# A change to a kernel

A Trainium2 kernel in Tile. Each change is traced through the code before it is run; then its result is given, and at the end why.

## The inputs

From the reference program:

~~~python
D_MODEL = 1024
BATCH = 1
SEQ = 2048
DEPTH = 1
PLE_DIM = 256
MIX_WIDTH = D_MODEL
HEAD_DIM = 64
ATT_WIDTH = MIX_WIDTH // 2
N_ATT_HEADS = ATT_WIDTH // HEAD_DIM
SG_WIDTH = MIX_WIDTH - ATT_WIDTH
N_SG_GROUPS = 8
SG_GROUP_DIM = SG_WIDTH // N_SG_GROUPS
CHUNK = 128
Q_BLOCK = 128
D_FF = 4 * D_MODEL
IN_PROJ_WIDTH = 3 * ATT_WIDTH + N_ATT_HEADS + 2 * SG_WIDTH
EPS = 1e-6
kernel_name = "hybrid_fox_gmlp_sandwich_ple"
_drawn_inputs = setup_inputs
def setup_inputs(seed: int = 0) -> dict:
    key = jax.random.key(seed)
    ks = jax.random.split(key, 24)
    n = jax.random.normal
    f32 = jnp.float32
    def gain(k, shape):
        return 1.0 + 0.05 * n(k, shape, f32)
    x = n(ks[0], (BATCH, SEQ, D_MODEL), f32)
    p = n(ks[1], (DEPTH, BATCH, SEQ, PLE_DIM), f32)
    w_in = n(ks[2], (DEPTH, D_MODEL, IN_PROJ_WIDTH), f32) * D_MODEL ** -0.5
    f_bias = (jnp.linspace(1.0, 5.0, N_ATT_HEADS, dtype=f32)[None, :]
              + 0.1 * n(ks[3], (DEPTH, N_ATT_HEADS), f32))
    sg_ln_g = gain(ks[4], (DEPTH, SG_WIDTH))
    sg_ln_b = 0.02 * n(ks[5], (DEPTH, SG_WIDTH), f32)
    sg_w = n(ks[6], (DEPTH, N_SG_GROUPS, CHUNK, CHUNK), f32) * CHUNK ** -0.5
    sg_b = 1.0 + 0.02 * n(ks[7], (DEPTH, N_SG_GROUPS, CHUNK), f32)
    att_out_g = gain(ks[8], (DEPTH, ATT_WIDTH))
    sg_out_g = gain(ks[9], (DEPTH, SG_WIDTH))
    w_out = n(ks[10], (DEPTH, MIX_WIDTH, D_MODEL), f32) * MIX_WIDTH ** -0.5
    pre_mix_g = gain(ks[11], (DEPTH, D_MODEL))
    post_mix_g = gain(ks[12], (DEPTH, D_MODEL))
    pre_ffn_g = gain(ks[13], (DEPTH, D_MODEL))
    post_ffn_g = gain(ks[14], (DEPTH, D_MODEL))
    w_ff1 = n(ks[15], (DEPTH, D_MODEL, D_FF), f32) * D_MODEL ** -0.5
    w_ff2 = n(ks[16], (DEPTH, D_FF, D_MODEL), f32) * D_FF ** -0.5
    ple_w = n(ks[17], (DEPTH, PLE_DIM, D_MODEL), f32) * PLE_DIM ** -0.5
    ple_gate_w = n(ks[18], (DEPTH, D_MODEL, D_MODEL), f32) * D_MODEL ** -0.5
    ple_gate_b = 0.02 * n(ks[19], (DEPTH, D_MODEL), f32)
    return {"x": x, "p": p, "w_in": w_in, "f_bias": f_bias,
            "sg_ln_g": sg_ln_g, "sg_ln_b": sg_ln_b, "sg_w": sg_w, "sg_b": sg_b,
            "att_out_g": att_out_g, "sg_out_g": sg_out_g, "w_out": w_out,
            "pre_mix_g": pre_mix_g, "post_mix_g": post_mix_g,
            "pre_ffn_g": pre_ffn_g, "post_ffn_g": post_ffn_g,
            "w_ff1": w_ff1, "w_ff2": w_ff2,
            "ple_w": ple_w, "ple_gate_w": ple_gate_w, "ple_gate_b": ple_gate_b}
def setup_inputs(seed=0):
    import zlib
    import numpy as np
    out = dict(_drawn_inputs(seed))
    spreads = {}
    factors = {'sg_ln_g': 25.573, 'sg_ln_b': 59.997, 'sg_b': 45.445, 'ple_gate_b': 29.08}
    for name, (base, spread) in spreads.items():
        noise = np.random.default_rng([zlib.crc32(name.encode()), seed]).standard_normal(out[name].shape)
        drawn = base * np.exp(spread * noise) if base else spread * noise
        out[name] = __import__('jax').numpy.asarray(drawn.astype(out[name].dtype))
    for name, factor in factors.items():
        out[name] = (out[name] * factor).astype(out[name].dtype)
    return out
~~~

## The kernel

This version passes the check below. Parts that the changes do not touch are left out, as marked.

~~~python
from contextlib import ExitStack
import concourse.bass as bass
import concourse.tile as tile
from concourse import mybir
from concourse.masks import make_identity
from concourse._compat import with_exitstack
F32 = mybir.dt.float32
F32R = mybir.dt.float32r
AF = mybir.ActivationFunctionType
ALU = mybir.AluOpType
AX = mybir.AxisListType
PSUM = bass.MemoryType.PSUM
DRAM = bass.MemoryType.DRAM
P = 128
S = 2048
D = 1024
H = 8
HD = 64
AW = 512
FF = 4096
PLE = 256
NT = S // P
TB = 512
NB = S // TB
KC = D // P
EPS = 1e-6
NEG = -1e30
@with_exitstack
def trunk(ctx, tc, x, p, w_in, f_bias, sg_ln_g, sg_ln_b, sg_w, sg_b, att_out_g, sg_out_g,
# ... lines 30 to 32 left out
    def pool(stack, name, bufs=1, space=None, side="left"):
        kw = {} if space is None else {"space": space}
        return stack.enter_context(tc.tile_pool(name=name, bufs=bufs, side=side, reuse_waits="tile", **kw))
    sc, ve, po, pe, sy = nc.scalar, nc.vector, nc.gpsimd, nc.tensor, nc.sync
# ... lines 37 to 39 left out
    dram = ctx.enter_context(tc.tile_pool(name="dram", bufs=1, space=DRAM))
    qS = dram.tile([H, P + 2, S], F32, name="qS")
    kS = dram.tile([H, P + 2, S], F32, name="kS")
    vS = dram.tile([H, P, NT, P], F32, name="vS")
    ysS = dram.tile([P, NT, 4, 2, P], F32, name="ysS")
    attS = dram.tile([S, AW], F32, name="attS")
    hS = dram.tile([S, D], F32, name="hS")
    yS = dram.tile([S, D], F32, name="yS")
    cS = dram.tile([KC, P, S], F32, name="cS")
    jS = dram.tile([7, 2, P, 2, 512], F32, name="jS")
    hidS = dram.tile([FF // P, P, S], F32, name="hidS")
    const = ctx.enter_context(tc.tile_pool(name="const", bufs=1))
    ident = const.tile([P, P], F32, name="ident")
    make_identity(nc, ident)
    mhalf = const.tile([P, 8], F32, name="mhalf")
    ve.memset(mhalf, -0.5)
    hr_all = const.tile([P, NT], F32, name="hr_all")
    mix_stack = ExitStack()
    const1 = mix_stack.enter_context(tc.tile_pool(name="const1", bufs=1))
    widep = mix_stack.enter_context(tc.tile_pool(name="widep", bufs=1))
    c_all = const1.tile([P, NT, H], F32, name="c_all")
    c0_all = const1.tile([P, NB, H], F32, name="c0_all")
    dmask_r = const1.tile([P, P], F32R, name="dmask")
# ... lines 63 to 66 left out
    ident_r = const1.tile([P, P], F32R, name="ident_r")
    ve.tensor_copy(ident_r, ident)
    def bcast(pool, name, v, n):
        t = pool.tile([P, n], F32, name=name)
        sy.dma_start(t, v[0].partition_broadcast(P))
        return t
    def per_part(pool, name, v, n):
        t = pool.tile([P, n], F32, name=name)
        sy.dma_start(t, v[0].rearrange("(k p) -> p k", p=P))
        return t
    def split(dst, src, hi="pool", lo="dve"):
        if hi == "pool":
            po.tensor_scalar(dst[:, 0], src, 1.0, 0.0, ALU.mult, ALU.add)
        elif hi == "act":
            sc.copy(dst[:, 0], src)
        else:
            ve.tensor_copy(dst[:, 0], src)
        e = {"dve": ve, "pool": po}[lo]
        e.tensor_tensor(dst[:, 1], src, dst[:, 0].bitcast(F32), ALU.subtract)
    def mm3(ps, l, r, first, last):
        pe.matmul(ps, l[0], r[0], start=first, stop=False)
        pe.matmul(ps, l[0], r[1], start=False, stop=False)
        pe.matmul(ps, l[1], r[0], start=False, stop=last)
    def rstd_of(pool, ss, n, width, name="rstd"):
        r = pool.tile([P, n], F32, name=name)
        ve.tensor_scalar(r, ss, 1.0 / width, EPS, ALU.mult, ALU.add)
        po.tensor_tensor(r, r, mhalf[:, :n], ALU.pow)
        return r
    def evac_split(dst, ps, scale, lo_out=None):
        sc.activation(dst[:, 0], ps, AF.Copy, scale=scale)
        ve.scalar_tensor_tensor(dst[:, 1], ps, scale, dst[:, 0].bitcast(F32), ALU.mult, ALU.subtract)
# ... lines 98 to 101 left out
    pM = pool(pmph, "pM", 2, PSUM)
    NKM = 2
    KM = [mst.tile([P, TB], F32R, name=f"KM{e}") for e in range(NKM)]
    QM = [mst.tile([P, TB], F32R, name=f"QM{e}") for e in range(2)]
# ... lines 106 to 109 left out
    def maxima(b):
        bs = slice(b * TB, (b + 1) * TB)
        def rows(h, mh):
            ps = pM.tile([P, 512], F32, name="pM")
            pe.transpose(ps[:8, :P], mh.rearrange("p a b -> p (a b)").bitcast(F32), ident)
            mr = msm.tile([8, P], F32, name="mr", bufs=1)
            sc.copy(mr, ps[:8, :P])
            for l in range(2):
                sy.dma_start(qS[h, P + l, bs].rearrange("(t i) -> t i", i=P), mr[4 * l:4 * l + 4])
        last = None
        ps = pM.tile([P, 512], F32, name="pM")
# ... lines 121 to 123 left out
        for h in range(H):
            q = QM[h % 2]
            sy.dma_start(q[:HD].bitcast(F32), qS[h, :HD, bs])
            mx = msm.tile([P, 4, 6], F32, name="mx")
            po.memset(mx, NEG)
            for c in range(b + 1):
# ... lines 130 to 133 left out
                for tt in range(4):
                    w = TB if c < b else P * (tt + 1)
                    ps = pM.tile([P, 512], F32, name="pM")
# ... lines 137 to 147 left out
            m = msm.tile([P, 4], F32, name="m")
            ve.tensor_reduce(m, mx, AX.X, ALU.max)
            ve.tensor_scalar(m, m, -1.0, c0_all[:, b, h:h + 1], ALU.mult, ALU.subtract)
            mh = msm.tile([P, 2, 4], F32R, name="mh")
# ... lines 152 to 157 left out
    def m_units(b):
        return H * (4 * (b + 1) + 1) + 1
    def put_v(b, tt, ps, st):
        evac_split(st, ps, 1.0)
        for hl in range(2):
            sy.dma_start(vS[:, :, 4 * b + tt, hl * HD:(hl + 1) * HD].rearrange("h p d -> p h d"),
                         st[:, hl].bitcast(F32).rearrange("p (h d) -> p h d", d=HD))
    class Filler:
        def __init__(self, gen, parts, ticks):
            self.gen, self.rate, self.due, self.left = gen, parts / max(1, ticks), 0.0, parts
        def tick(self):
            self.due += self.rate
            while self.due >= 1.0 and self.left:
                self.due -= 1.0
                self.left -= 1
                next(self.gen, None)
        def drain(self):
            for _ in self.gen:
                pass
    wide = [widep.tile([P, 2, 512], F32R, name=f"wide{e}") for e in range(16)]
    with ExitStack() as ph:
# ... lines 179 to 189 left out
        W_HI, W_LO = "act", "pool"
        g_pre = cst.tile([P, KC], F32, name="g_pre")
        g_sgo = cst.tile([P, 4], F32, name="g_sgo")
        fb = cst.tile([P, H], F32, name="fb")
        lng = cst.tile([P, AW], F32, name="lng")
        lnb = cst.tile([P, AW], F32, name="lnb")
        sgb = cst.tile([P, H], F32, name="sgb")
        ones = cst.tile([P, P], F32, name="ones")
        upper = cst.tile([P, P], F32, name="upper")
        sgwT = cst.tile([P, H, 2, P], F32R, name="sgwT")
        csum = cst.tile([P, NB + 1, H], F32, name="csum")
        def prep_consts():
            sy.dma_start(g_pre, pre_mix_g[0].rearrange("(k p) -> p k", p=P))
            sy.dma_start(fb, f_bias[0].partition_broadcast(P))
            sy.dma_start(g_sgo, sg_out_g[0].rearrange("(k p) -> p k", p=P))
            sy.dma_start(lng, sg_ln_g[0].partition_broadcast(P))
            sy.dma_start(lnb, sg_ln_b[0].partition_broadcast(P))
            sy.dma_start(sgb, sg_b[0].rearrange("g t -> t g"))
            ve.memset(csum[:, 0], 0.0)
            ve.memset(ones, 1.0)
            po.affine_select(out=upper, in_=ones, pattern=[[1, P]], compare_op=ALU.is_ge, fill=0.0,
                             base=0, channel_multiplier=-1)
        def prep_sgw():
            for g0 in (0, 4):
                ps = ptp.tile([P, 4, P], F32, name="tp")
                for g in range(4):
                    wn = wk.tile([P, P], F32, name="sgwn")
                    sy.dma_start(wn, sg_w[0, g0 + g])
                    po.affine_select(out=wn, in_=wn, pattern=[[-1, P]], compare_op=ALU.is_ge, fill=0.0,
                                     base=0, channel_multiplier=1)
                    pe.transpose(ps[:, g], wn, ident)
                sc.copy(sgwT[:, g0:g0 + 4, 0], ps)
                ve.tensor_tensor(sgwT[:, g0:g0 + 4, 1], ps, sgwT[:, g0:g0 + 4, 0].bitcast(F32), ALU.subtract)
        def x_load(b):
            st = {"xs": [], "ss": small.tile([P, 4, 2], F32, name="xss")}
            for tt in range(4):
                xt = xin.tile([P, D], F32, name="xt")
                r0 = b * TB + tt * P
                sy.dma_start(xt, x[r0:r0 + P])
                st["xs"].append(xt)
            return st
        def x_norm(st, parts):
            ss = st["ss"]
            for t0, t1 in parts:
                for tt in range(t0, t1):
                    for hf in range(2):
                        junk = sg1.tile([P, 512], F32, name="junk")
# ... lines 237 to 242 left out
                    ve.tensor_scalar(st["xs"][tt], st["xs"][tt], r[:, tt - t0:tt - t0 + 1], None, ALU.mult)
        def x_turn(st, b, kc, aT):
            ps = ptp.tile([P, 4, P], F32, name="tp")
            for tt in range(4):
                pe.transpose(ps[:, tt], st["xs"][tt][:, kc * P:(kc + 1) * P], ident)
            a = wide[b % 2 * KC + kc]
            evac_split(a, ps.rearrange("p a b -> p (a b)"), g_pre[:, kc:kc + 1])
            aT.append(a)
        def wgroup(c0, width, places=None):
            ts = []
            for kc in range(KC):
                raw = wrp.tile([P, 512], F32, name="wraw")
                sy.dma_start(raw[:, :width], w_in[kc * P:(kc + 1) * P, c0:c0 + width])
                t = places[kc] if places else wsp.tile([P, 2, 512], F32R, name="wsp")
                split(t[:, :, :width], raw[:, :width], hi=W_HI, lo=W_LO)
                ts.append(t)
            return ts
        GROUPS = ((2224, 344), (1880, 344), (1536, 344), (0, 512), (512, 512), (1024, 512))
        def block(b, aT, hooks, fill):
            ug = sg1.tile([P, 4, AW], F32, name="ug")
            gv = sg1.tile([P, 4, AW], F32, name="gv")
            s1 = small.tile([P, 4, 2], F32, name="s1")
            ss = small.tile([P, 4], F32, name="lnss")
            mu = small.tile([P, 4], F32, name="mu")
            zf = small.tile([P, 4, H], F32, name="zf")
            vn = sg1.tile([P, 2, 4, AW], F32R, name="vn")
            e = small.tile([P, 4, H], F32, name="lse")
            s_ = small.tile([P, 4, H], F32, name="lss")
            s2 = small.tile([P, 4, H], F32, name="lss2")
            pl = small.tile([P, 4, H], F32, name="lpl")
            car = small.tile([P, 5, H], F32, name="car")
            yss = small.tile([P, 4], F32, name="yss")
            ys = gv
            def v2_done(tt, ps):
                sc.activation(gv[:, tt, 168:], ps[:, :344], AF.Gelu_apprx_tanh, accum_out=s1[:, tt, 0:1])
            def uv_done(tt, ps):
                sc.activation(ug[:, tt, 336:], ps[:, :176], AF.Gelu_apprx_tanh)
                sc.activation(gv[:, tt, :168], ps[:, 176:344], AF.Gelu_apprx_tanh, accum_out=s1[:, tt, 1:2])
                ve.tensor_tensor(mu[:, tt:tt + 1], s1[:, tt, 0:1], s1[:, tt, 1:2], ALU.add)
                ve.tensor_scalar(mu[:, tt:tt + 1], mu[:, tt:tt + 1], -1.0 / AW, None, ALU.mult)
                ve.tensor_scalar(gv[:, tt], gv[:, tt], mu[:, tt:tt + 1], None, ALU.add)
                junk = sg1.tile([P, 512], F32, name="junk")
                sc.activation(junk, gv[:, tt], AF.Square, accum_out=ss[:, tt:tt + 1])
            def fu_done(tt, ps):
                ve.tensor_tensor(zf[:, tt], ps[:, :H], fb, ALU.add)
                sc.activation(ug[:, tt, :336], ps[:, H:344], AF.Gelu_apprx_tanh)
            def qk_done(dst, scale):
                def done(pr, ps):
                    st = stg.tile([P, 2, TB], F32R, name="stg")
                    evac_split(st, ps, scale)
                    for hl in range(2):
                        for o in range(2):
                            r0 = (hl if dst is qS else 1 - hl) * HD
                            sy.dma_start(dst[2 * pr + o, r0:r0 + HD, b * TB:(b + 1) * TB],
                                         st[o * HD:(o + 1) * HD, hl].bitcast(F32))
                return done
            def v_done(tt, ps):
                put_v(b, tt, ps, stg.tile([P, 2, TB], F32R, name="stg"))
# ... lines 301 to 319 left out
            def run_sum():
                ps = pmx.tile([P, 512], F32, name="pmx")
                pe.matmul(ps[:, :32], upper, pl.rearrange("p a h -> p (a h)"), start=True, stop=False)
                pe.matmul(ps[:, :32], ones, car[:, 0:4].rearrange("p a h -> p (a h)"), start=False, stop=True)
                ve.tensor_copy(c_all[:, 4 * b:4 * b + 4].rearrange("p a h -> p (a h)"), ps[:, :32])
            def turn_sum():
                ps = pmx.tile([P, 512], F32, name="pmx")
                for tt in range(4):
                    pe.transpose(ps[:H, tt * P:(tt + 1) * P], c_all[:, 4 * b + tt], ident)
                cT = small.tile([H, 2, TB], F32R, name="cT", bufs=1)
                evac_split(cT, ps[:H], -1.0)
                sy.dma_start(kS[:, P:, b * TB:(b + 1) * TB], cT.bitcast(F32))
            def layer_norm():
                r = rstd_of(small, ss, 4, AW, "lnr")
                for tt in range(4):
                    ve.scalar_tensor_tensor(gv[:, tt], gv[:, tt], r[:, tt:tt + 1], lng, ALU.mult, ALU.mult)
                    ve.tensor_tensor(gv[:, tt], gv[:, tt], lnb, ALU.add)
                    split(vn[:, :, tt], gv[:, tt])
            def mix(g2):
                ps = pmx.tile([P, 512], F32, name="pmx")
                for gg in range(2):
                    g = 2 * g2 + gg
                    gs = slice(g * HD, (g + 1) * HD)
                    o = ps[:, gg * 256:(gg + 1) * 256].rearrange("p (a d) -> p a d", d=HD)
                    mm3(o, (sgwT[:, g, 0], sgwT[:, g, 1]), (vn[:, 0, :, gs], vn[:, 1, :, gs]), True, True)
                    ve.scalar_tensor_tensor(ys[:, :, gs], o, sgb[:, g:g + 1], ug[:, :, gs], ALU.add, ALU.mult)
            def y_norm():
                for tt in range(4):
                    junk = sg1.tile([P, 512], F32, name="junk")
                    sc.activation(junk, ys[:, tt], AF.Square, accum_out=yss[:, tt:tt + 1])
                r = rstd_of(small, yss, 4, AW, "yr")
                for tt in range(4):
                    ve.tensor_scalar(ys[:, tt], ys[:, tt], r[:, tt:tt + 1], None, ALU.mult)
            def y_turn(fc):
                ps = ptp.tile([P, 4, P], F32, name="tp")
                for tt in range(4):
                    pe.transpose(ps[:, tt], ys[:, tt, fc * P:(fc + 1) * P], ident)
                st = stg.tile([P, 2, TB], F32R, name="stg")
                evac_split(st, ps.rearrange("p a b -> p (a b)"), g_sgo[:, fc:fc + 1])
                for hl in range(2):
                    sy.dma_start(ysS[:, 4 * b:4 * b + 4, fc, hl], st[:, hl].bitcast(F32).rearrange("p (t i) -> p t i", i=P))
# ... lines 361 to 368 left out
            for gi, (c0, width) in enumerate(GROUPS):
                if gi == 5 and b == NB - 1:
                    break
                for n in range(4):
                    ps = pacc.tile([P, 512], F32, name="pacc")
# ... lines 374 to 394 left out
        for kc in range(KC):
# ... lines 396 to 419 left out
    yp = pool(ph, "yp")
    wsm = pool(ph, "wsm", 2)
    pT = pool(ph, "pT", 1, PSUM)
    pW = pool(ph, "pW", 1, PSUM)
    acs = pool(aph, "acs", side="right")
    small = pool(aph, "small2", 2, side="right")
    pp = pool(aph, "pp", 5, side="right")
    accp = pool(aph, "accp", 2, side="right")
    pS = pool(aph, "pS", 2, PSUM, side="right")
# ... lines 429 to 431 left out
    KCOLS = 2 * S
    NQ = 3
    KA = acs.tile([P, KCOLS], F32R, name="KA")
    KS = acs.tile([P, KCOLS], F32R, name="KS")
    V = acs.tile([P, KCOLS // P, P], F32R, name="V")
    QB = [acs.tile([P, TB], F32R, name=f"QB{e}") for e in range(NQ)]
    QS = [acs.tile([P, TB], F32R, name=f"QS{e}") for e in range(NQ)]
    w_o = [wide[2 * kc:2 * kc + 2] for kc in range(KC)]
    def pad_q(e):
        po.memset(QB[e][HD:].bitcast(F32), 0.0)
    def pad_k(c):
        cs = slice(c * TB, (c + 1) * TB)
        po.memset(KA[HD:, cs].bitcast(F32), 0.0)
        po.memset(KA[HD:HD + 2, cs].bitcast(F32), 1.0)
# ... lines 446 to 449 left out
    def load_wo(n):
        kc, hs = n // 2, slice(n % 2 * 512, (n % 2 + 1) * 512)
        raw = yp.tile([P, 512], F32, name="xt2", bufs=2)
        sy.dma_start(raw, w_out[kc * P:(kc + 1) * P, hs])
        split(w_o[kc][n % 2], raw)
    blk = {}
    def bias_of(b):
        if b in blk:
            return blk[b]
        n = 4 * (b + 1)
        bias = small.tile([P, NT, H], F32, name="bias", bufs=2)
        ve.scalar_tensor_tensor(bias[:, :n], c_all[:, :n], -1.0,
                                c0_all[:, b].unsqueeze(1).broadcast_to([P, n, H]), ALU.mult, ALU.add)
        blk[b] = bias
        return blk[b]
    heads = [(b, h) for h in range(H) for b in range(2)] + [(b, h) for b in range(2, NB) for h in range(H)]
    def slot(k):
        b, h = heads[k]
        n = TB * (b + 1)
        return h % 4 * 2 * TB if b < 2 else KCOLS - n if b == 2 and h % 2 else (h % (KCOLS // n)) * n
    def qset(k):
        return k % NQ
    def load_kv(k):
        b, h = heads[k]
        n0, n = TB if b == 1 else 0, TB * (b + 1)
        k0, k1 = slot(k) + n0, slot(k) + n
        sy.dma_start(KS[:, k0:k1].bitcast(F32), kS[h, :P, n0:n])
        sy.dma_start(KA[:HD, k0:k1].bitcast(F32), kS[h, HD:P, n0:n])
        sy.dma_start(V[:, k0 // P:k1 // P].bitcast(F32), vS[h, :, n0 // P:n // P])
    def load_q(k):
        b, h = heads[k]
        bs = slice(b * TB, (b + 1) * TB)
        e = qset(k)
        sy.dma_start(QS[e][:HD].bitcast(F32), qS[h, :HD, bs])
        sy.dma_start(QS[e][HD:].bitcast(F32), qS[h, :HD, bs])
        sy.dma_start(QB[e][:HD + 2].bitcast(F32), qS[h, HD:, bs])
    accs, outs = {}, {}
    HI_DVE = ((), (), (), (1, 4, 7, 10))
    SUM_DVE = ((), (), (), (2, 5, 8, 11))
    LO_POOL = ((), (), (), ())
    def scores(k, j):
# ... lines 491 to 493 left out
        off = max(0, j - 4 * b) * P
        js = slice(k0 + j * P, k0 + (j + 1) * P)
        ps = pS.tile([P, 512], F32, name="pS")
        pe.matmul(ps[:, off:], KS[:, js], QS[e][:, off:], start=True, stop=False)
        diag = j >= 4 * b
        by_pe = diag and b < MASKB
        pe.matmul(ps[:, off:], KA[:, js], QB[e][:, off:], start=False, stop=not by_pe)
        if by_pe:
            pe.matmul(ps[:, off:off + P], dmask_r, ident_r, start=False, stop=True)
        if j == 0:
            accs[k] = accp.tile([P, TB], F32, name="acc")
        acc = accs[k]
        pr = acc if j == 0 else pp.tile([P, TB], F32, name="pr")
        sc.activation(pr[:, off:], ps[:, off:], AF.Exp, bias=bias_of(b)[:, j, h:h + 1])
        if diag and not by_pe:
            po.affine_select(out=pr[:, off:off + P], in_=pr[:, off:off + P], pattern=[[1, P]],
                             compare_op=ALU.is_ge, fill=0.0, base=0, channel_multiplier=-1)
        hl = pp.tile([P, 2, TB], F32R, name="hl")
        if j % 12 in HI_DVE[b]:
            ve.tensor_copy(hl[:, 0, off:], pr[:, off:])
        else:
            sc.copy(hl[:, 0, off:], pr[:, off:])
        (po if j % 12 in LO_POOL[b] else ve).tensor_tensor(hl[:, 1, off:], pr[:, off:], hl[:, 0, off:].bitcast(F32),
                                                       ALU.subtract)
# ... lines 518 to 520 left out
    def weigh(k, j, hl):
        b, h = heads[k]
        nj = 4 * (b + 1)
        off = max(0, j - 4 * b) * P
        if j == 0:
            outs[k] = pO.tile([P, 512], F32, name="pO")
        o = outs[k]
        vj = V[:, slot(k) // P + j]
        pe.matmul(o[:, off:], vj, hl[:, 0, off:], start=j == 0, stop=False)
        pe.matmul(o[:, off:], vj, hl[:, 1, off:], start=False, stop=j == nj - 1)
    def finish(k):
        b, h = heads[k]
        os = accp.tile([P, TB], F32, name="os", bufs=1)
        sc.copy(os, outs.pop(k))
        acc = accs.pop(k)
        yield
        lt = pT.tile([P, 4, P], F32, name="pT")
        for tt in range(4):
            pe.transpose(lt[:, tt], acc[:, tt * P:(tt + 1) * P], ident)
        l = small.tile([P, 4], F32, name="l")
# ... lines 541 to 543 left out
        yt = pT.tile([P, 4, P], F32, name="pT")
        for tt in range(4):
            pe.transpose(yt[:, tt], os[:, tt * P:(tt + 1) * P], ident)
        lo = small.tile([P, 4, HD], F32, name="ylo", bufs=1)
        sc.copy(lo, yt[:, :, HD:])
        ve.tensor_tensor(lo, yt[:, :, :HD], lo, ALU.add)
        yo = small.tile([P, 4, HD], F32, name="yo")
# ... lines 551 to 553 left out
    def project(b):
        def load(tt):
            r0 = b * TB + tt * P
            yn = yp.tile([P, AW], F32, name="yn", bufs=2)
            sy.dma_start(yn, attS[r0:r0 + P])
            ss = wsm.tile([P, 1], F32, name="ass")
            junk = yp.tile([P, AW], F32, name="yjunk")
            sc.activation(junk, yn, AF.Square, accum_out=ss)
            r = rstd_of(wsm, ss, 1, AW, "ar")
            ve.scalar_tensor_tensor(yn, yn, r, g_att, ALU.mult, ALU.mult)
            return yn
        yn = load(0)
        yield
        nb = 0
        for tt in range(4):
            r0 = b * TB + tt * P
            ys_t = yp.tile([P, 4, 2, P], F32R, name="ysT")
            sy.dma_start(ys_t.bitcast(F32), ysS[:, r0 // P])
            ps = pT.tile([P, 4, P], F32, name="pT")
            for fc in range(4):
# ... lines 574 to 576 left out
            ya_t = yp.tile([P, 2, 4, P], F32R, name="yaT", bufs=2)
            evac_split(ya_t, ps, 1.0)
            yT = [(ya_t[:, 0, fc], ya_t[:, 1, fc]) for fc in range(4)] + [(ys_t[:, fc, 0], ys_t[:, fc, 1]) for fc in range(4)]
            yield
            ss2 = wsm.tile([P, 2], F32, name="zss")
            hss = wsm.tile([P, 2], F32, name="hss")
            zs, xs = [], []
            for hf in range(2):
                hs = slice(hf * 512, (hf + 1) * 512)
                xt = yp.tile([P, 512], F32, name="xt2", bufs=2)
                sy.dma_start(xt, x[r0:r0 + P, hs])
                xs.append(xt)
                z = yp.tile([P, 512], F32, name="z2", bufs=2)
                zs.append(z)
                if pm_free and nb % 3:
                    ps = pM.tile([P, 512], F32, name="pM")
                else:
                    ps = pW.tile([P, 512], F32, name="pW")
                nb += 1
                for n, kc in enumerate((4, 5, 6, 7, 3, 2, 0, 1)):
                    mm3(ps, yT[kc], (w_o[kc][hf][:, 0], w_o[kc][hf][:, 1]),
                        n == 0, n == KC - 1)
                    yield
                sc.copy(z, ps)
                junk = yp.tile([P, AW], F32, name="yjunk")
                sc.activation(junk, z, AF.Square, accum_out=ss2[:, hf:hf + 1])
            ve.tensor_tensor(ss2[:, 0:1], ss2[:, 0:1], ss2[:, 1:2], ALU.add)
            r = rstd_of(wsm, ss2[:, 0:1], 1, D, "zr")
            for hf in range(2):
                hs = slice(hf * 512, (hf + 1) * 512)
                ve.scalar_tensor_tensor(zs[hf], zs[hf], r, g_post[:, hs], ALU.mult, ALU.mult)
                ve.tensor_tensor(zs[hf], zs[hf], xs[hf], ALU.add)
                sy.dma_start(hS[r0:r0 + P, hs], zs[hf])
                junk = yp.tile([P, AW], F32, name="yjunk")
                sc.activation(junk, zs[hf], AF.Square, accum_out=hss[:, hf:hf + 1])
            ve.tensor_tensor(hss[:, 0:1], hss[:, 0:1], hss[:, 1:2], ALU.add)
            hr = hr_all[:, r0 // P:r0 // P + 1]
            ve.tensor_scalar(hr, hss[:, 0:1], 1.0 / D, EPS, ALU.mult, ALU.add)
            po.tensor_tensor(hr, hr, mhalf[:, :1], ALU.pow)
            yield
    MASKB = 4
    LA = 4
    NPROJ = 1 + 4 * 18
    P2PARTS = 110
    LVSTEPS = 54
    M3PART = 0.25
    nstep = [4 * (b + 1) for b, _ in heads]
    steps = [(k, j) for k in range(len(heads)) for j in range(nstep[k])]
    hls = {}
    late = None
    pm_free = False
    kv_next = q_next = 0
    def fetch(k):
        nonlocal kv_next, q_next
        while q_next < len(heads) and q_next <= k + NQ - 1:
            load_q(q_next)
            if q_next < 2:
# ... lines 634 to 636 left out
        while kv_next < len(heads):
            b = heads[kv_next][0]
            if kv_next > (k + 6 if b < 2 else k + 1) and not (kv_next == 2 * H and k >= 2 * H - 4):
                break
            load_kv(kv_next)
            kv_next += 1
    class Spread:
        def __init__(self, *gens):
            self.gens, self.due = list(gens), 0.0
        def tick(self, rate):
            self.due += rate
            while self.due >= 1.0 and self.gens:
                if next(self.gens[0], "end") == "end":
                    self.gens.pop(0)
                else:
                    self.due -= 1.0
        def drain(self):
            while self.gens:
                for _ in self.gens.pop(0):
                    pass
    def late_v():
        for tt in range(4):
            ps = pW.tile([P, 512], F32, name="pW")
            ts = slice(tt * P, (tt + 1) * P)
            for kc in range(KC):
                a, w = wide[KC + kc], wide[kc]
                mm3(ps, (a[:, 0, ts], a[:, 1, ts]), (w[:, 0], w[:, 1]), kc == 0, kc == KC - 1)
                yield
            put_v(NB - 1, tt, ps, pp.tile([P, 2, TB], F32R, name="hl"))
            yield
            yield
    lv = Spread(late_v())
    mx3 = Spread(maxima(NB - 1))
    proj = Spread()
    n3 = m_units(NB - 1)
    rates = {0: (M3PART * n3 / 96, 0), 1: (M3PART * n3 / 96, 0), 2: ((1 - M3PART) * n3 / 94, P2PARTS / 96),
             3: (0, (3 * NPROJ - P2PARTS) / 120)}
    ahead = 0
    WO = {i: n for i, n in zip(range(56, 104, 3), (8, 9, 10, 11, 12, 13, 14, 15, 6, 7, 4, 5, 0, 1, 2, 3))}
    for i, (k, j) in enumerate(steps):
        b, h = heads[k]
        if j == 0:
            fetch(k)
        if b == 3 and not pm_free:
            mx3.drain()
            pm_free = True
        mx3.tick(rates[b][0])
        if b < 2:
            lv.tick(40 / LVSTEPS)
        while ahead < len(steps) and ahead <= i + LA:
            hls[steps[ahead]] = scores(*steps[ahead])
            ahead += 1
        if i in WO:
            load_wo(WO[i])
        weigh(k, j, hls.pop((k, j)))
        if late is not None and (j in (0, 1, 3) if b == 0 else j == 1 or j >= 3):
            bb, hh = heads[late[0]]
            if next(late[1], "end") == "end":
                late = None
                if hh == H - 1:
                    proj.gens.append(project(bb))
        if j == nstep[k] - 1:
            if late is not None:
# ... lines 700 to 702 left out
                if hh == H - 1:
                    proj.gens.append(project(bb))
            late = (k, finish(k))
        proj.tick(rates[b][1])
    for _ in late[1]:
# ... lines 708 to 711 left out
    TF = 1024
    FCH = 256
    TMP = 3
    BSHORT = False
    NF = FF // FCH
    KH = KC // 2
    NBF = S // TF
# ... lines 719 to 727 left out
    pf1 = pool(fps, "pf1", 3, PSUM, side="right")
    g_pf = per_part(fsm, "g_pf", pre_ffn_g, KC)
    v_t = fsm.tile([P, 512], F32, name="v")
    x_t = fsm.tile([P, 512], F32, name="x")
    ws = fsm.tile([P, 2, 2, P], F32, name="ws")
    px = [w1q.tile([P, 4, P], F32, name=f"px{e}") for e in range(3)]
    def w1_places(pl):
        all = pl.tile([P, 3, KC, P], F32, name="w1raw")
        raw = [all[:, e] for e in range(3)]
        wp = [pl.tile([P, 2, 512], F32R, name=f"w1p{e}") for e in range(2)]
        return all, raw, wp, [w[:, e].rearrange("p (h k c) -> p h k c", h=2, k=2) for w in wp for e in range(2)]
    _, w1raw, _, w1p = w1_places(w1q)
    B = [[None] * KH for _ in range(8)]
    for k in range(2):
        for m in range(1, 8):
            B[m][k] = cta.tile([P, 2, 512], F32R, name=f"B{m}_{k}")
    Bn = [row[:] for row in B]
    def halves_of(dst, src, hi, lo):
        if hi == "act":
            sc.copy(dst[:, 0], src)
        else:
            (po if hi == "pool" else ve).tensor_scalar(dst[:, 0], src, 1.0, 0.0, ALU.mult, ALU.add)
        (po if lo == "pool" else ve).tensor_tensor(dst[:, 1], src, dst[:, 0].bitcast(F32), ALU.subtract)
    nps = 0
    pf2 = None
    def new_ps():
        nonlocal nps
        nps += 1
        if pf2 is None or nps % 8 < 3:
            return pf1.tile([P, 512], F32, name="pf1")
        return pf2.tile([P, 512], F32, name="pf2")
    def new_tmp():
        return tmp.tile([P, 512], F32, name="tmp")
    def normed(hx, kc, g):
        t0 = g * 4
        sy.dma_start(hx, hS[t0 * P:(t0 + 4) * P, kc * P:(kc + 1) * P].rearrange("(a p) c -> p a c", p=P))
        po.tensor_tensor(hx, hx, hr_all[:, t0:t0 + 4].unsqueeze(2).broadcast_to([P, 4, P]), ALU.mult)
    def turned(hx):
        ps = new_ps()
        for a in range(4):
            pe.transpose(ps[:, a * P:(a + 1) * P], hx[:, a], ident)
        return ps
    def turn(kc, g, hx):
        normed(hx, kc, g)
        yield
        ps = turned(hx)
        hx = hx.rearrange("p a b -> p (a b)")
        sc.activation(hx, ps, AF.Copy, scale=g_pf[:, kc:kc + 1])
        sy.dma_start(cS[kc, :, g * 512:(g + 1) * 512], hx)
        yield
    def join(k, place, raws):
        for e, (jh, l) in enumerate(((0, 0), (1, 1), (1, 0), (0, 1))):
            sy.dma_start(raws[e], cS[KH * jh + k, :, l * 512:(l + 1) * 512])
        ra, rd, rc, rb = raws
        halves_of(B[2][k], ra, "pool", "dve")
        halves_of(B[5][k], rd, "act", "dve")
        for m, x, y, op, e in ((1, ra, rd, ALU.add, po), (4, rc, ra, ALU.subtract, ve), (3, rb, rd, ALU.subtract, ve),
                               (7, rc, rd, ALU.add, po), (6, ra, rb, ALU.add, po)):
            t = place()
            e.tensor_tensor(t, x, y, op)
            halves_of(B[m][k], t, "act", "dve")
    def join_now(k, b, place, done, ra, rd, h1, h2):
        for n, (hx, dst, jh, l) in enumerate(((h1, ra, 0, 0), (h2, rd, 1, 1), (h1, None, 1, 0), (h2, None, 0, 1))):
            kc = KH * jh + k
            g = g_pf[:, kc:kc + 1]
# ... lines 793 to 795 left out
            if n < 2:
                sc.activation(dst, ps, AF.Copy, scale=g)
                m = 2 + 3 * n
                halves_of(place(m), dst, "pool", "dve")
                done(m)
                if n == 1:
                    t = new_tmp()
                    po.tensor_tensor(t, ra, rd, ALU.add)
                    halves_of(place(1), t, "act", "dve")
                    done(1)
            else:
                for m, r, op in ((4, ra, ALU.subtract), (7, rd, ALU.add)) if n == 2 else ((3, rd, ALU.subtract), (6, ra, ALU.add)):
                    t = new_tmp()
                    ve.scalar_tensor_tensor(t, ps, g, r, ALU.mult, op)
                    halves_of(place(m), t, "act", "dve")
                    done(m)
            yield
    flat = [t.rearrange("p a b -> p (a b)") for t in px]
    def prep_first():
        pa = w1raw[0].rearrange("p k f -> p (k f)")
        pb = w1raw[1].rearrange("p k f -> p (k f)")
        v4, x4 = (t.rearrange("p (a b) -> p a b", b=P) for t in (v_t, x_t))
        n = 0
        for k in range(2):
            now = join_now(k, 0, lambda m: B[m][k], lambda m: None, pa[:, :512], pa[:, 512:], v4, x4)
            for g in range(2):
                for kc in (2 + k, 6 + k):
# ... lines 823 to 826 left out
    def prep_next():
        for k in (3, 2, 1, 0):
            def place(m):
                return Bn[m][k % 2 if Bn[m][1] is not None else 0]
            def done(m):
                if k > 1:
                    sy.dma_start(jS[m - 1, k - 2], place(m).bitcast(F32))
            yield from join_now(k, 1, place, done, flat[0], flat[1], px[2], px[2])
    pfill = Filler(prep_first(), 16, NPROJ - 10)
    for n, _ in enumerate(project(NB - 1)):
        pfill.tick()
    pfill.drain()
    ph.close()
    pmph.close()
    mix_stack.close()
    fl = ExitStack()
    ctb = pool(fl, "ctb")
    jts = ExitStack()
    jt = pool(jts, "jt")
    pf2 = pool(fps, "pf2", 5, PSUM)
    for k in range(2, KH):
        for m in range(1, 8):
            B[m][k] = Bn[m][k] = ctb.tile([P, 2, 512], F32R, name=f"B{m}_{k}")
    def A(c, j):
        return c, slice(KH * j, KH * (j + 1))
    terms = ((2, A(1, 0), A(1, 1), ALU.add), (5, A(0, 0), A(0, 1), ALU.add), (1, A(0, 0), A(1, 1), ALU.add),
             (4, A(1, 1), None, None), (3, A(0, 0), None, None),
             (7, A(0, 1), A(1, 1), ALU.subtract), (6, A(1, 0), A(0, 0), ALU.subtract))
    NU = NBF * NF
    run = []
    for u in range(NU):
        if u % NF == 0:
            run += [(u, n, q) for q in range(2) for n in range(7)]
        else:
            run += [(u, n, q) for n in range(7) for q in range(2)]
    raws, nraw, nleft = {}, 0, 0
    lefts = {}
    def load_w1(u, c):
        nonlocal nraw
        t = w1raw[nraw % 3]
        nraw += 1
        f0 = u % NF * FCH + c * P
        sy.dma_start(t, w_ff1[:, f0:f0 + P].rearrange("(k p) f -> p k f", p=P))
        raws[u, c] = t
    def left(i):
        nonlocal nleft
        u, n, q = run[i]
        for c in (1, 0):
            if (u, c) not in raws:
                load_w1(u, c)
        if i % 14 == 0 and u + 1 < NU:
            load_w1(u + 1, 1)
        _, x, y, op = terms[n]
        x, y = (z and raws[u, z[0]][:, z[1]][:, 2 * q:2 * q + 2] for z in (x, y))
        w = w1p[nleft % 4]
        nleft += 1
# ... lines 883 to 887 left out
        lefts[i] = w
        if i % 14 == 13 and u + 1 < NU:
            load_w1(u + 1, 0)
    def square(u, c, th, src):
        r = new_tmp()
        if isinstance(src, tuple):
            ve.tensor_tensor(r, src[0], src[1], ALU.add)
            src = r
        sc.activation(r, src, AF.Relu)
        sc.activation(r, r, AF.Square)
        t0 = u // NF * TF + th * 512
        sy.dma_start(hidS[u % NF * 2 + c, :, t0:t0 + 512], r)
    pss = {}
    def ff1(i, Bk):
        u, n, q = run[i]
        m = terms[n][0]
        if q == 0:
            pss[m] = new_ps()
        ps = pss[m]
        w = lefts.pop(i)
        for k in (2 * q, 2 * q + 1):
            b = Bk[m][k]
            mm3(ps, (w[:, 0, k % 2], w[:, 1, k % 2]), (b[:, 0], b[:, 1]), k == 0, k == KH - 1)
        if q == 0:
            return
        if m == 2:
            sc.copy(x_t, ps)
        elif m == 5:
            ve.tensor_tensor(v_t, ps, x_t, ALU.add)
# ... lines 917 to 922 left out
        elif m == 3:
            t = new_tmp()
            sc.copy(t, ps)
            f = pss[5]
            ve.tensor_tensor(f, f, t, ALU.add)
            square(u, 0, 1, f)
# ... lines 929 to 931 left out
        else:
            square(u, 1, 1, (ps, v_t))
    for k in range(2, KH):
        pl = [jt.tile([P, 512], F32, name=f"j{k}_{e}") for e in range(9)]
        free = pl[4:]
        join(k, lambda: free.pop(0), pl[:4])
    jts.close()
    ctc = pool(fl, "ctc")
    for k in range(2):
        for m in range(1, 8):
            Bn[m][k] = None if BSHORT and (m, k) == (6, 1) else ctc.tile([P, 2, 512], F32R, name=f"C{m}_{k}")
# ... lines 943 to 948 left out
    after = {6: ("A00", "B01"), 7: ("A01", "B11"), 4: ("B10",), 2: ("A11", "B00", "A10")}
    steps2 = [(b, u, m, k) for b in range(NBF) for u in range(NU2) for m in order for k in range(4)]
    raw2, LT, RT, ops2 = {}, [], [], {}
    def load_raw(name, b, u):
        i, j = int(name[1]), int(name[2])
        if name[0] == "A":
            t0 = b * TF + i * 512
            c0 = 8 * u + 4 * j
            sy.dma_start(raw2[name], hidS[c0:c0 + 4, :, t0:t0 + 512].rearrange("c p t -> p c t"))
        else:
            r0 = u * 1024 + i * 512
            sy.dma_start(raw2[name], w_ff2[r0:r0 + 512, j * 512:(j + 1) * 512].rearrange("(c p) d -> p c d", p=P))
    sums = [x_t, v_t, ws.rearrange("p a k c -> p (a k c)")]
    nsum = 0
    SUMS = (lambda m, k, l: m in (1, 6, 7) and k == (1 if l else 3), lambda m, k, l: m in (1, 6, 7) and k == (1 if l else 3))
    def combos(i):
        nonlocal nsum
        b, u, m, k = steps2[i]
        lr = []
        for ring, term in ((LT, lterm[m]), (RT, rterm[m])):
# ... lines 969 to 976 left out
            halves_of(dst, src, "act", "dve")
            lr.append(dst)
        ops2[i] = lr
        if k == 3 and (b, u) != (NBF - 1, NU2 - 1):
            for name in after.get(m, ()):
                load_raw(name, *((b, u + 1) if u + 1 < NU2 else (b + 1, 0)))
    def ff2_done(b, u, m, ps):
        am = acc[m]
        for tt in range(4):
            if u == 0:
                sc.copy(am[tt], ps[tt])
            else:
                ve.tensor_tensor(am[tt], ps[tt], am[tt], ALU.add)
        if u < NU2 - 1:
            return
        def comb(d, s, op, e, tt):
            e.tensor_tensor(acc[d][tt], acc[d][tt], acc[s][tt], op)
        for tt in range(4):
            if m == 6:
                def f(tt=tt):
                    comb(6, 1, ALU.add, ve, tt)
                    comb(1, 5, ALU.subtract, po, tt)
                    comb(6, 3, ALU.add, po, tt)
                    comb(3, 5, ALU.add, ve, tt)
            elif m == 7:
                def f(tt=tt):
                    comb(7, 1, ALU.add, po, tt)
            elif m == 4:
                def f(tt=tt):
                    comb(7, 4, ALU.add, ve, tt)
            elif m == 2:
                def f(tt=tt):
                    comb(4, 2, ALU.add, po, tt)
                    comb(6, 2, ALU.subtract, ve, tt)
                    post(b, 1, tt, acc[4][tt], acc[6][tt])
            else:
                break
            tail.append(f)
        if m == 2:
            tail[-4:-4] = [lambda tt=tt: post(b, 0, tt, acc[7][tt], acc[3][tt]) for tt in range(4)]
    def post(b, th, tt, lo, hi):
        r0 = b * TF + th * 512 + tt * P
        ss = small.tile([P, 2], F32, name="fss")
        for hf, a in enumerate((lo, hi)):
            sc.activation(acc[1][tt], a, AF.Square, accum_out=ss[:, hf:hf + 1])
        ve.tensor_tensor(ss[:, 0:1], ss[:, 0:1], ss[:, 1:2], ALU.add)
        r = rstd_of(small, ss[:, 0:1], 1, D, "fr")
        for hf, a in enumerate((lo, hi)):
            hs = slice(hf * 512, (hf + 1) * 512)
            ve.scalar_tensor_tensor(a, a, r, g_qf[:, hs], ALU.mult, ALU.mult)
            sy.dma_start(yS[r0:r0 + P, hs], a)
    nl = 0
    fill = Filler(prep_next(), 32, 13 * 14)
    for i, (u, n, q) in enumerate(run):
# ... lines 1031 to 1037 left out
        if i == (NF + 2) * 14:
# ... lines 1039 to 1044 left out
            for name in ("A00", "A01", "B11"):
                raw2[name] = lrp.tile([P, 4, 512], F32, name=name)
            w1all, w1raw, w1x, w1p = w1_places(w1q)
            LT += [lrq.tile([P, 2, 512], F32R, name=f"L{e}") for e in range(4)]
            RT += [lrq.tile([P, 2, 512], F32R, name=f"R{e}") for e in range(4)]
# ... lines 1050 to 1063 left out
    accp = pool(fl, "accp3")
# ... lines 1065 to 1070 left out
    acc = {m: [accp.tile([P, 512], F32, name=f"acc{m}_{tt}") for tt in range(4)] for m in order}
    LT += [w1x[0], lrx.tile([P, 2, 512], F32R, name="L5")]
    RT += [w1x[1], lrx.tile([P, 2, 512], F32R, name="R5")]
    for name in ("B01", "A11", "B00", "A10", "B10"):
        if name == "B01":
            raw2[name] = w1all.rearrange("p a k f -> p (a k f)")[:, :2048].rearrange("p (k d) -> p k d", k=4)
        else:
            raw2[name] = (rwb if name == "B10" else rwa).tile([P, 4, 512], F32, name=name)
        load_raw(name, 0, 0)
    wple = [[gcs.tile([P, 2, 512], F32R, name=f"wp{hf}{kc}") for kc in range(2)] for hf in range(2)]
    sums += [gcs.tile([P, 512], F32, name="sum")]
    pTs = gcs.tile([P, 2, 2, 2, P], F32R, name="pT4")
# ... lines 1083 to 1087 left out
    def load_wide(dst, src):
        nonlocal nst
        raw = stage[nst % 4] if nst >= 4 else new_tmp()
        nst += 1
        sy.dma_start(raw, src)
        halves_of(dst, raw, "act" if nst % 2 else "pool", "dve")
    def load_h(t):
        ht = raw2[("A00", "A01")[t // 2 % 2]][:, t % 2 * 2:t % 2 * 2 + 2].rearrange("p a b -> p (a b)")
        sy.dma_start(ht, hS[t * P:(t + 1) * P])
        for hf in range(2):
            hs = slice(hf * 512, (hf + 1) * 512)
            y = new_tmp()
            sy.dma_start(y, yS[t * P:(t + 1) * P, hs])
            ve.tensor_tensor(ht[:, hs], ht[:, hs], y, ALU.add)
        hts[t] = ht
    def turn_p(t):
        pt = acc[5][0][:, t % 2 * PLE:(t % 2 + 1) * PLE]
        sy.dma_start(pt, p[t * P:(t + 1) * P])
        ps = new_ps().rearrange("p (a b) -> p a b", b=P)
        for kc in range(2):
            pe.transpose(ps[:, kc], pt[:, kc * P:(kc + 1) * P], ident)
        evac_split(pTs[:, t % 2], ps[:, :2], 1.0)
    def turn_h(t):
        for g in range(2):
            ps = new_ps().rearrange("p (a b) -> p a b", b=P)
            for kk in range(4):
                kc = 4 * g + kk
                pe.transpose(ps[:, kk], hts[t][:, kc * P:(kc + 1) * P], ident)
            evac_split(hT[2 * (t % 2) + g].rearrange("p h (k c) -> p h k c", k=4), ps, 1.0)
    def gate(t):
        pT = pTs[:, t % 2]
        for hf in range(2):
# ... lines 1120 to 1137 left out
    def wg_in(dsts):
        for dst in dsts:
            n = len(wgt[0]) + len(wgt[1])
            hf, kc = n // KC, n % KC
            load_wide(dst, ple_gate_w[kc * P:(kc + 1) * P, hf * 512:(hf + 1) * 512])
            wgt[hf].append(dst)
# ... lines 1144 to 1146 left out
    for i, (b, u, m, k) in enumerate(steps2):
# ... lines 1148 to 1159 left out
        L, R = ops2.pop(i)
        for tt in range(4):
# ... lines 1162 to 1170 left out
        if i == last - 5:
            rws.close()
            hTp = pool(fr, "hTp", side="right")
            hT += [hTp.tile([P, 2, 512], F32R, name=f"hT{e}") for e in range(2)]
            rws2.close()
            wgp = pool(fr, "wgp", side="right")
            wg_in([wgp.tile([P, 2, 512], F32R, name=f"wg{e}") for e in range(6)])
# ... lines 1178 to 1191 left out
        for _ in range(2):
# ... lines 1193 to 1196 left out
_INS = ["x", "p", "w_in", "f_bias", "sg_ln_g", "sg_ln_b", "sg_w", "sg_b", "att_out_g", "sg_out_g",
        "w_out", "pre_mix_g", "post_mix_g", "pre_ffn_g", "post_ffn_g", "w_ff1", "w_ff2",
        "ple_w", "ple_gate_w", "ple_gate_b"]
def kernel(**inputs):
# ... lines 1201 to 1205 left out
    for name in _INS:
        a = _np.ascontiguousarray(inputs[name])
        arrays[f"in_{name}_dram"] = a
        args.append(nc.dram_tensor(f"in_{name}_dram", a.shape, mybir.dt.from_np(a.dtype), kind="ExternalInput").ap())
    args.append(nc.dram_tensor("out_0_dram", (1, S, D), F32, kind="ExternalOutput").ap())
# ... lines 1211 to 1215 left out
~~~

## The check

Each version is built for the chip and then run in the instruction-level simulator with its race detector on. The run must end, and the outputs must be finite and agree with the reference within bounds. A version can fail by a data race, a semaphore race, a deadlock, NaN or inf, wrong values, a read of memory that it has not written, or a refusal by the build. The simulator fills memory that was never written with NaN and refuses most reads of bytes that still belong to an earlier tile. Tile gives a tile its slot at its first write; tiles of one tag take their slots in the order in which the code first writes them, while other ready work may be reordered; a deadlock over slots is found when the kernel is built. The race detector takes semaphore waits and drains, with what follows from them, as order. Queue order serves between TensorE's matmuls and transposes, except in the row-tile case below; on another engine it does not order a compute instruction's write after an earlier compute instruction's read, whatever the distance. It also counts as data races, when nothing orders them, two engines on one PSUM bank and 32-partition quadrant, reads included; two matmuls from different row tiles of one tiling mode into one bank and quadrant; and two Pool instructions in which different Q7 cores both read or both write the same 16 partitions, the cores being counted from each operand's start partition. A wait on an engine's compute instruction covers its earlier compute instructions. Most reads of SBUF or PSUM bytes last written under another tensor's name are refused, padding included.

## Change 1, to the kernel above

~~~diff
--- before.py
+++ after.py
@@ -618,7 +618,7 @@
     LA = 4
     NPROJ = 1 + 4 * 18
     P2PARTS = 110
-    LVSTEPS = 54
+    LVSTEPS = 60
     M3PART = 0.25
     nstep = [4 * (b + 1) for b, _ in heads]
     steps = [(k, j) for k in range(len(heads)) for j in range(nstep[k])]
@@ -672,7 +672,7 @@
     rates = {0: (M3PART * n3 / 96, 0), 1: (M3PART * n3 / 96, 0), 2: ((1 - M3PART) * n3 / 94, P2PARTS / 96),
              3: (0, (3 * NPROJ - P2PARTS) / 120)}
     ahead = 0
-    WO = {i: n for i, n in zip(range(56, 104, 3), (8, 9, 10, 11, 12, 13, 14, 15, 6, 7, 4, 5, 0, 1, 2, 3))}
+    WO = {i: n for i, n in zip(range(62, 110, 3), (8, 9, 10, 11, 12, 13, 14, 15, 6, 7, 4, 5, 0, 1, 2, 3))}
     for i, (k, j) in enumerate(steps):
         b, h = heads[k]
         if j == 0:
~~~

### Trace

1. Hunks.
 - `LVSTEPS` 54 → 60: the `lv.tick(40 / LVSTEPS)` rate falls from 0.741 to 0.667. This touches when `late_v` runs: tag `pW`, tag `hl`, reads of `wide[0..15]`, writes of `vS`.
 - `WO`: keys 56..101 become 62..107 (16 keys, step 3), with n unchanged. This touches tag `xt2` (pool `yp`, `bufs=2`) and the writes of `w_o`, that is `wide[n]`.

2. `late_v` by hand. Each tt has 8 matmul yields plus 2, so 40 in all. At 2/3 per step, next 1 falls at i=1, next 20 near i=29, next 38 (last `mm3`) near i=56, next 39 (last `put_v`) near i=58, and the end near i=61. `b < 2` covers 16 heads × 6 steps on average = 96 steps, i=0..95. The generator therefore finishes inside the range.

3. Does the first `load_wo` overwrite `wide[8]` before `late_v` has read it? It is written at i=62, after the last read near i=56. All reads precede it in program order, and Tile makes the write wait for them. Closed by `range(62, 110, 3)` against a step near 56.

4. Is `vS` for chunk 3 written before it is read? Only b=3 heads (k≥24) read it, and `load_kv` runs at most to k+1 there, with `put_v` at i≤59. Closed.

5. Can the moved `put_v` run out of `hl` slots (5)? At `lv.tick` in step i, the tiles of steps i..i+3 are live, which is four, and `put_v` takes the fifth. The next `scores` tile can wait for its DMA or for `weigh(i)`; neither needs the new tile. The next tt's first `mm3` on the single `pW` comes two nexts, about 3 steps, later. Closed.

6. Does `project(0)` read `w_o` before it is written? Head (0,7) is k=14, steps 84..87. `rates[1][1]` is 0, so project starts at i=96 with rate 110/96 = 1.1458. Nexts completed after step i are floor((i−95)·1.1458).
 - Yields per tt: 1 after `yaT`, 16 matmuls, 1 at the end = 18, which agrees with `NPROJ = 1 + 4 * 18`.
 - Next 3 is hf=0, kc=4: i=98. Next 9 (`wide[0]`): i=103, loaded at 98. Next 10 (`wide[2]`): 9·1.1458=10.3, so i=104, loaded at 104 by `load_wo(2)`, which stands before `proj.tick` in the same step.
 - Next 17 (`wide[1]`): i=110, loaded at 101. Next 18 (`wide[3]`): i=111, loaded at 107.
 Every write comes first in code order, so no stale data is read.

7. Are there `xt2` slots for the later loads? `load_wo` takes `yp.tile([P, 512], F32, name="xt2", bufs=2)`, and `project` takes the same tag for each hf and holds both in `xs`. First writes in code order:
 - i=98: raw(0), then xt(hf0) at next 3.
 - i=101: raw(1), in raw(0)'s slot.
 - i=104: raw(2), after raw(1) is released by its `split`.
 - i=105: next 11 (10·1.1458=11.46) opens hf=1, so xt(hf1) takes raw(2)'s slot once that split is done.
 - i=107: raw(3). Both slots now belong to xt(hf0) and xt(hf1).

8. When is either xt released? Its only reader is `ve.tensor_tensor(zs[hf], zs[hf], xs[hf], ALU.add)`. That needs `zs[hf]` scaled by `r`, `r` needs `ss2[:, 1:2]`, and this needs `sc.copy(z, ps)` of hf=1, after all eight `mm3`. The last of those, kc=1, reads `w_o[1][1]` = `wide[3]`. Its writer is `split(w_o[kc][n % 2], raw)` in `load_wo(3)`, which needs raw(3), which needs an xt slot. The cycle is raw(3) → xt release → `r` → hf=1 sum → `wide[3]` → raw(3).

9. Can reordering break the cycle? Tiles of one tag are first written in code order, so raw(3) cannot take a slot before xt(hf1). Giving xt(hf1) a slot earlier does not help either, and the matmul on `wide[3]` cannot precede its write, since it stands later in code. With the old keys the last load was at i=101, before i=105, so the third tile never met two held ones. `reuse_waits="tile"` adds no slot.

10. Weighing. The riskiest-looking shift, the `wide` overwrite, is ordered. The `xt2` cycle is certain on every schedule and needs no left-out line: the yield count is confirmed by `NPROJ`. The forecast is a deadlock over slots of tag `xt2`, found when the kernel is built.

Verdict before the run: it deadlocks (chance of passing: 4 in 100).

### Result

The version deadlocked.

~~~text
DeadlockException: Deadlock detected!
Tile xt2_8267 (needed by I-8268, InstDMACopy from kernel.py::453) is waiting for a slot of tag 'xt2' (without tag= or offset=, a tile's tag is its name) of pool 'yp' (bufs=2); all of that tag's slots are held by xt2_8066, xt2_8230.
Tile ysT_8822 (needed by I-8823, InstDMACopy from kernel.py::571) is waiting for a slot of tag 'ysT' (without tag= or offset=, a tile's tag is its name) of pool 'yp' (bufs=1); all of that tag's slots are held by ysT_8441.
Tile pW_8483 (needed by I-8484, InstMatmult from kernel.py::87) is waiting for a slot of tag 'pW' (without tag= or offset=, a tile's tag is its name) of pool 'pW' (bufs=1); all of that tag's slots are held by pW_8233.
Tile yn_9585 (needed by I-9586, InstDMACopy from kernel.py::558) is waiting for a slot of tag 'yn' (without tag= or offset=, a tile's tag is its name) of pool 'yp' (bufs=2); all of that tag's slots are held by yn_8448, yn_8829.
Tile acc_9076 (needed by I-9077, InstActivation from kernel.py::507) is waiting for a slot of tag 'acc' (without tag= or offset=, a tile's tag is its name) of pool 'accp' (bufs=2); all of that tag's slots are held by acc_8512, acc_8781.
Tile os_9216 (needed by I-9217, InstTensorCopy from kernel.py::534) is waiting for a slot of tag 'os' (without tag= or offset=, a tile's tag is its name) of pool 'accp' (bufs=1); all of that tag's slots are held by os_8923.
Tile pS_9251 (needed by I-9252, InstMatmult from kernel.py::497) is waiting for a slot of tag 'pS' (without tag= or offset=, a tile's tag is its name) of pool 'pS' (bufs=2); all of that tag's slots are held by pS_9073, pS_9230.
Tile pr_9233 (needed by I-9234, InstActivation from kernel.py::507) is waiting for a slot of tag 'pr' (without tag= or offset=, a tile's tag is its name) of pool 'pp' (bufs=5); all of that tag's slots are held by pr_9093, pr_9119, pr_9140, pr_9163, pr_9208.
[cut]
~~~

## Why change 1 failed

Another version passed the same check. Against the failing version (the hunks that bear on the fault; 6 others are left out):

~~~diff
--- before.py
+++ after.py
@@ -672,7 +676,7 @@
     rates = {0: (M3PART * n3 / 96, 0), 1: (M3PART * n3 / 96, 0), 2: ((1 - M3PART) * n3 / 94, P2PARTS / 96),
              3: (0, (3 * NPROJ - P2PARTS) / 120)}
     ahead = 0
-    WO = {i: n for i, n in zip(range(62, 110, 3), (8, 9, 10, 11, 12, 13, 14, 15, 6, 7, 4, 5, 0, 1, 2, 3))}
+    WO = {i: n for i, n in zip(range(56, 104, 3), (8, 9, 10, 11, 12, 13, 14, 15, 6, 7, 4, 5, 0, 1, 2, 3))}
     for i, (k, j) in enumerate(steps):
         b, h = heads[k]
         if j == 0:
~~~

`load_wo` and `project` share `yp` tag `xt2` with `bufs=2`. `project(0)` begins at i=96 at rate 110/96. Its first tt takes one `xt` at i=98 (next 3) and the second at i=105 (next 11). Both stay held until `ve.tensor_tensor(zs[hf], zs[hf], xs[hf], ALU.add)`. That add needs `r`, which needs both sums, so also the hf=1 `mm3` on `w_o[1][1]`, that is `wide[3]`.

The changed `WO` puts `load_wo(3)` at i=107, after both were taken. Its raw tile needs a slot, and its `split` writes `wide[3]`. The load waits for the add and the add waits for the load.

The message shows it: `xt2_8267`, needed by the DMA I-8268, waits while `xt2_8066` and `xt2_8230` hold both slots. These are likely the two `xt`. `pW_8233`, likely the hf=1 sum, blocks `pW_8483`; the other listed waits likely follow from this.

The repair restores `range(56, 104, 3)`, so the last load falls at i=101, before the second `xt`. That cures the cycle. The deciding rule, that one tag's tiles are first written in code order and wait for a free slot, comes from the check's text; the message confirms the wait.

On a chip. The build stops while the instructions are being ordered, so no program exists and nothing reaches a chip.

The trace in hindsight. The forecast was right, by the real cause. Steps 7 and 8 decided it: two held `xt` tiles at i=105, the third `xt2` tile at i=107, and the dependency through `wide[3]`. Recounted: floor(9·1.1458)=10 at i=104, floor(10·1.1458)=11 at i=105, 18 at i=111; `late_v` makes 40 yields, the 38th at i=57. The result settles the doubt of step 9: the scheduler found no order around the cycle. Step 6 leaned on partly left-out lines for when `project(0)` is appended, and step 5 on partly left-out `scores`. The closures in steps 3 to 5, on `wide`, `vS` and `hl`, were not run to an end, since the build stopped.

To carry over. When a load is moved later in a hand-timed schedule, list every tile of its slot tag in code order at the new step, and check that the tag's slots are not all held by tiles whose release depends on the data this load brings.
